# A change to a kernel

A Trainium2 kernel in Tile. Each change is traced through the code before it is run; then its result is given, and at the end why.

## The inputs

From the reference program:

~~~python
D_MODEL = 1024
BATCH = 1
SEQ = 512
DEPTH = 2
GRID_W = 64
CTX_LEN = 256
N_MIXERS = 3
EPS = 1e-6
N_HEADS = 16
N_KV_HEADS = 4
HEAD_DIM = D_MODEL // N_HEADS
Q_PER_KV = N_HEADS // N_KV_HEADS
QKV_DIM = (N_HEADS + 2 * N_KV_HEADS) * HEAD_DIM
ROPE_THETA = 10000.0
Q_BLOCK = 128
POOL_WINDOWS = (2, 4, 8, 16)
POOL_GROUP = D_MODEL // len(POOL_WINDOWS)
SSM_D_INNER = 2 * D_MODEL
SSM_HEAD_DIM = 64
SSM_HEADS = SSM_D_INNER // SSM_HEAD_DIM
SSM_GROUPS = 4
SSM_HPG = SSM_HEADS // SSM_GROUPS
SSM_STATE = 128
SSM_CONV = 4
SSM_CHUNK = 128
SSM_GN = SSM_GROUPS * SSM_STATE
SSM_CONV_DIM = SSM_D_INNER + 2 * SSM_GN
SSM_IN_DIM = SSM_D_INNER + SSM_CONV_DIM + 2 * SSM_HEADS
DT_MIN = 0.001
DT_MAX = 0.1
MOE_GROUPS = 4
MOE_EXPERTS_PER_GROUP = 8
MOE_EXPERTS = MOE_GROUPS * MOE_EXPERTS_PER_GROUP
MOE_TOPK = 2
MOE_HIDDEN = 512
MOE_BLOCK = 256
N_ATTN_LAYERS = (DEPTH + 2) // N_MIXERS
N_POOL_LAYERS = (DEPTH + 1) // N_MIXERS
N_SSM_LAYERS = DEPTH // N_MIXERS
~~~

The reference program's inputs, by name, type and shape:

~~~text
x: float32 [1, 512, 1024]
c: float32 [1, 1024]
ctx: float32 [1, 256, 1024]
c_ctx: float32 [1024]
w_ada: float32 [2, 1024, 6144]
b_ada: float32 [2, 6144]
norm_mix_g: float32 [2, 1024]
norm_ffn_g: float32 [2, 1024]
final_norm_g: float32 [1024]
attn_w_qkv: float32 [1, 1024, 1536]
attn_w_o: float32 [1, 1024, 1024]
attn_q_norm_g: float32 [1, 64]
attn_k_norm_g: float32 [1, 64]
pool_w: float32 [1, 4, 256, 256]
pool_scale: float32 [1, 1024]
ssm_w_in: float32 [0, 1024, 5184]
ssm_conv_w: float32 [0, 4, 3072]
ssm_conv_b: float32 [0, 3072]
ssm_dt_bias: float32 [0, 2, 32]
ssm_a_log: float32 [0, 2, 32]
ssm_d: float32 [0, 2, 32]
ssm_norm_g: float32 [0, 2048]
ssm_w_out: float32 [0, 2048, 1024]
moe_w_router_group: float32 [2, 1024, 4]
moe_w_router_expert: float32 [2, 1024, 32]
moe_w_gate_up: float32 [2, 32, 1024, 1024]
moe_w_down: float32 [2, 32, 512, 1024]
~~~

## The kernel

This version passes the check below. Parts that the changes do not touch are left out, as marked.

~~~python
from collections import deque
from contextlib import ExitStack
import numpy as np
import concourse.bass as bass
import concourse.tile as tile
from concourse import bacc, mybir
from concourse.bass import ds
from concourse.bass_utils import run_bass_kernel_spmd
F32 = mybir.dt.float32
F32R = mybir.dt.float32r
BF16 = mybir.dt.bfloat16
I32 = mybir.dt.int32
# ... lines 13 to 16 left out
D = 1024
KD = D // 128
SEQ = 512
NT = SEQ // 128
CTX = 256
NC_ = CTX // 128
NKEY = SEQ + CTX
# ... lines 24 to 80 left out
class Stream:
# ... lines 82 to 86 left out
    def add(self, src, shape, key=None):
# ... lines 88 to 98 left out
    def get(self, *key):
        while True:
            for n, (k, t) in enumerate(self.ready):
                if not key or k == key:
                    del self.ready[n]
                    return t
            self.fill(max(self.limit, self.out + 1))
    def done(self, n=1):
        self.out -= n
        self.fill()
# ... lines 109 to 119 left out
    def tile(self, shape, dt, tag=None, name=None, bufs=None):
        tag = self.names.get(tag, tag)
        return self.pool.tile(shape, dt, tag=tag, name=name, bufs=self.bufs[tag])
# ... lines 123 to 126 left out
    def tile(self, shape, dt, tag=None, name=None, bufs=None):
        self.n[tag] += 1
        return self.tiles[tag][self.n[tag] % len(self.tiles[tag])]
class Kernel:
# ... lines 131 to 167 left out
        self.xt = [self.big([128, 2, D], F32, "x") for _ in range(2)]
        for j in range(NT):
            self.nc.sync.dma_start(self.x(j), self.a["x"][j * 128:(j + 1) * 128])
    def x(self, j):
        return self.xt[j // 2][:, j % 2]
    def load_consts(self):
# ... lines 174 to 193 left out
        self.cols = cp.tile([128, 144], F32, name="cols")
# ... lines 195 to 205 left out
    def plan_stream(self):
        a = self.a
        st = self.st = Stream(self.nc, self.s8)
# ... lines 209 to 266 left out
    def ada_begin(self, ps, i, b, tag="ada"):
# ... lines 268 to 270 left out
    def ada_part(self):
# ... lines 272 to 280 left out
        if self.ada_k == 4 * KD:
            self.ada_rows = self.sm.tile([128, 512], F32, name="ada_rows", bufs=1)
            nc.vector.tensor_copy(self.ada_rows, self.ada_ps)
    def ada_sums(self, i, b, other=()):
        nc = self.nc
        acc = self.big([128, 2048], F32, "acc")
        self.acc.append(acc)
        for k in range(KD):
            w = self.st.get("ada", i, b, k)
            for j in range(4):
                q = slice(j * 512, (j + 1) * 512)
                if k in other:
                    nc.scalar.activation(w[:, q] if k else acc[:, q], w[:, q], AF.Copy, scale=self.cond[:, k, 0:1])
# ... lines 294 to 299 left out
                if j == 3:
                    self.st.done()
                yield
    def ada_sums2(self, i, b):
        nc = self.nc
        acc = self.big([128, 2048], F32, "acc")
        self.acc.append(acc)
        for k in range(KD):
            w = self.st.get("ada", i, b, k)
            u, v = slice(0, ADA_CUT), slice(ADA_CUT, 2048)
            if k:
                nc.vector.scalar_tensor_tensor(acc[:, u], w[:, u], self.cond[:, k, 0:1], acc[:, u], op0=ALU.mult, op1=ALU.add)
                nc.scalar.activation(w[:, v], w[:, v], AF.Copy, scale=self.cond[:, k, 0:1])
                nc.gpsimd.tensor_tensor(acc[:, v], acc[:, v], w[:, v], op=ALU.add)
            else:
                nc.vector.tensor_scalar(acc[:, u], w[:, u], self.cond[:, k, 0:1], None, op0=ALU.mult)
                nc.scalar.activation(acc[:, v], w[:, v], AF.Copy, scale=self.cond[:, k, 0:1])
            self.st.done()
            yield
    def ada_total(self, i, b, no_dve=False):
# ... lines 320 to 325 left out
        rows = self.sm.tile([128, 512], F32, name="ada_rows", bufs=1)
        (nc.scalar.copy if no_dve else nc.vector.tensor_copy)(rows, p)
        return lambda: self.ada_place(i, b, rows, no_dve=no_dve)
    def ada_some(self, n):
        for _ in range(n):
            k = next(self.ada, None)
            if k is None:
                return
            if k == 0:
                self.ada_begin(self.ps, 0, 1)
# ... lines 336 to 343 left out
    def ada_place(self, i, b, rows, tag="tr", no_dve=False):
        nc = self.nc
        eng = nc.gpsimd if no_dve else nc.vector
        if b:
            q = slice(64 * (b - 1), 64 * b)
            eng.tensor_tensor(self.gates[q], self.gates[q], rows[q], op=ALU.add)
# ... lines 350 to 353 left out
        gains = {1: self.cols[:, 16 + 8 * i:24 + 8 * i], 4: self.cols[:, 32 + 8 * i:40 + 8 * i]}
        tv = lambda z: z.rearrange("p (j n) -> p n j", j=2)
        for m in (2 * b, 2 * b + 1):
            if m in (2, 5):
                continue
            for cond in range(2 if (i == 0 and m < 2) else 1):
                t = self.cp.tile([128, KD], F32, name=f"mod{i}{m}{cond}")
                j0 = 2 * (m % 2)
                bias = self.cols[:, 48 + 48 * i + 8 * m:56 + 48 * i + 8 * m]
# ... lines 363 to 366 left out
                eng.tensor_tensor(tv(t), src, tv(bias), op=ALU.add)
# ... lines 368 to 370 left out
    def row_bcast(self, bank, m, g, eng=None):
        nc = self.nc
        for h in range(2):
# ... lines 374 to 376 left out
            (nc.scalar.copy if eng is nc.scalar else nc.vector.tensor_copy)(g[:, h * 512:(h + 1) * 512], p)
    def rstd_steps(self, r, ss, first, name):
        nc, sm, n = self.nc, self.sm, r.shape[1]
        v, t = (sm.tile([128, n], F32, name=name + z) for z in "vt")
        nc.vector.scalar_tensor_tensor(v, ss, 1.0 / D, first, op0=ALU.mult, op1=ALU.add)
        nc.scalar.activation(r, v, AF.Sqrt)
        yield
        nc.vector.reciprocal(r, r)
        nc.vector.tensor_mul(t, r, r)
        nc.vector.tensor_mul(t, t, v)
        nc.vector.tensor_scalar(t, t, -0.5, 1.5, op0=ALU.mult, op1=ALU.add)
        nc.vector.tensor_mul(r, r, t)
        yield
    def rstd_of(self, ss, n, d, name, fill=None):
        nc, sm = self.nc, self.sm
        v = sm.tile([128, n], F32, name=name + "v")
        nc.vector.tensor_scalar(v, ss, 1.0 / d, EPS, op0=ALU.mult, op1=ALU.add)
        r = sm.tile([128, n], F32, name=name + "r")
# ... lines 395 to 398 left out
        t = sm.tile([128, n], F32, name=name + "t")
# ... lines 400 to 404 left out
    def sumsq(self, xs, outs):
        nc = self.nc
        ss = self.sm.tile([128, len(xs)], F32, name="ss")
        for j, x in enumerate(xs):
            junk = outs[j]
            if j % 2 == 0:
                nc.scalar.activation(junk, x, AF.Square, accum_out=ss[:, j:j + 1])
            else:
                nc.vector.scalar_tensor_tensor(junk, x, 1.0, x, op0=ALU.mult, op1=ALU.mult, accum_out=ss[:, j:j + 1])
        return ss
    def big(self, shape, dt, name):
        return self.s8.tile(shape, dt, tag="s8", name=name)
    def split(self, w, hi, lo, eng=None):
        self.nc.scalar.activation(hi, w, AF.Copy)
        (eng or self.nc.vector).tensor_tensor(lo, w, hi.bitcast(F32), op=ALU.subtract)
    def weight_parts(self, *key, engs=(None,)):
        whl, steps = {}, []
        def step(h, k):
            if k == 0:
                w = self.st.get(*key, h)
                for part in range(2):
                    whl[part, h] = self.big([128, 4, 512], F32R, "whl")
                whl[h] = w
            self.split(whl[h][:, k], whl[0, h][:, k], whl[1, h][:, k], engs[k % len(engs)])
            if k == 3:
                self.st.done()
        return whl, deque(lambda h=h, k=k: step(h, k) for h in range(2) for k in range(4))
    def matmul3(self, p, lhs, whl, ks=range(KD), half=None):
        for k in ks:
            if half and k == KD // 2:
                half()
            for n, (pa, pb) in enumerate(((0, 0), (0, 1), (1, 0))):
                self.nc.tensor.matmul(p, lhs(pa, k), whl[pb, k // 4][:, k % 4], start=(k + n == 0), stop=(k == KD - 1 and n == 2))
    def attention_layer(self, sa):
# ... lines 439 to 443 left out
        self.ps = Banks(pool(sa, "psA", 1, space=PSUM), {"o": 1, "ada": 1}, {"lg": "ada"})
# ... lines 445 to 448 left out
        with ExitStack() as s2:
            self.pp = pool(s2, "P", 2)
            self.attend()
    def project(self, s1):
        nc, a, st, pool, sm, ps, ps3 = self.nc, self.a, self.st, self.pool, self.sm, self.ps, self.ps3
        ap = self.ap
        tp = pool(s1, "tmpA", 1)
        rest = self.big([128, 6 * NT * HD + 256], F32, "rest")
# ... lines 457 to 465 left out
        self.ada_begin(ps, 0, 0)
        st.fill(KD + 2)
        self.load_x()
        st.limit = 3
# ... lines 470 to 476 left out
        xn = [self.big([128, 2, D], F32, "xn") for _ in range(3)]
        xnj = lambda j: xn[j // 2][:, j % 2]
        def square(js, n, eng, ss):
            x, o = self.xc[:, js[n] - NT] if js[n] >= NT else self.x(js[n]), xnj(js[n])
            if eng is nc.scalar:
                nc.scalar.activation(o, x, AF.Square, accum_out=ss[:, n:n + 1])
            else:
                nc.vector.scalar_tensor_tensor(o, x, 1.0, x, op0=ALU.mult, op1=ALU.mult, accum_out=ss[:, n:n + 1])
        def scale(js, n, eng, r):
            x, o = self.xc[:, js[n] - NT] if js[n] >= NT else self.x(js[n]), xnj(js[n])
            if eng is nc.scalar:
                nc.scalar.activation(o, x, AF.Copy, scale=r[:, n:n + 1])
            else:
                eng.tensor_scalar(o, x, r[:, n:n + 1], 0.0, op0=ALU.mult, op1=ALU.add)
        js = (4, 5)
        ss = sm.tile([128, 2], F32, name="ss2")
        square(js, 0, nc.scalar, ss)
        square(js, 1, nc.vector, ss)
        r = self.rstd_of(ss, 2, D, "n2")
        scale(js, 0, nc.vector, r)
        scale(js, 1, nc.scalar, r)
        hT, ph = {}, {}
        def h_turn(cond, k):
# ... lines 500 to 502 left out
            else:
                if k % 2 == 0:
                    ph["c"] = ps3.tile([128, 512], F32, tag="mm", name="ph") if k < 6 else ps.tile([128, 512], F32, tag="o", name="ph")
# ... lines 506 to 509 left out
        def h_make(cond, k):
            tg = f"q{k % 3 + 1}"
            h32 = tp.tile([128, 512], F32, tag=tg, bufs=2, name="h32")
            if cond == 0:
                if k % 4 == 0:
                    for part in range(2):
                        hT[part, k // 4] = self.big([128, 4, SEQ], F32R, "hT")
# ... lines 517 to 520 left out
            for z in range(1 + cond):
                A, B = (self.AB[0, m, cond][:, k + z:k + z + 1] for m in (1, 0))
                nc.scalar.activation(h32[:, z * w:(z + 1) * w], ph.pop((cond, k + z)), AF.Identity, bias=B, scale=A)
            nc.vector.tensor_copy(hi, h32)
            (nc.vector if k % 4 < 2 else nc.gpsimd).tensor_tensor(lo, h32, hi.bitcast(F32), op=ALU.subtract)
        for k in range(KD):
            h_turn(1, k)
        for _ in range(4 * KD):
# ... lines 529 to 531 left out
        ss = sm.tile([128, NT], F32, name="ss4")
        for _ in range(4):
            work.popleft()()
        self.ada_end()
        for part in range(2):
            hT[part, 2] = self.big([128, KD, CTX], F32R, "hTc")
        for z in range(4):
            h_make(1, 2 * z)
            for _ in range((0, 1, 1, 2)[z]):
                work.popleft()()
            if z >= 2:
                square(js, 2 * z - 4, nc.scalar, ss)
                square(js, 2 * z - 3, nc.vector, ss)
        r = self.rstd_of(ss, NT, D, "n4")
        for j, eng in enumerate((nc.scalar, nc.gpsimd, nc.vector, nc.gpsimd)):
            scale(js, j, eng, r)
        heads = lambda z: z.rearrange("p (h d) -> p h d", d=HD)
        def product(ch, j, whl, half=None):
            p = self.ps3.tile([128, 512], F32, tag="mm", name="pmm")
            if j < NT:
                self.matmul3(p, lambda z, k: hT[z, k // 4][:, k % 4, j * 128:(j + 1) * 128], whl, half=half)
            else:
                self.matmul3(p, lambda z, k: hT[z, 2][:, k, (j - NT) * 128:(j - NT + 1) * 128], whl, half=half)
            return p
        def turned(ch, j, p, meanwhile):
            nh, tab = (8, tabs["q"]) if ch < 2 else (NKV, tabs["k"])
            w = nh * HD
            sq = tp.tile([128, 512], F32, tag="q2", name="sq", bufs=2)
            nc.scalar.activation(sq[:, :w], p[:, :w], AF.Square)
            placed()
            if self.v is None:
                self.v = self.big([128, NT + NC_, NKV * HD], F32, "v")
            if ch == 2:
                nc.scalar.activation(self.v[:, j], p[:, 256:512], AF.Copy)
            ss = sm.tile([128, nh], F32, name=f"ssh{nh}")
            nc.vector.tensor_reduce(ss, heads(sq[:, :w]), axis=AX, op=ALU.add)
            r = self.rstd_of(ss, nh, HD, f"h{nh}", meanwhile)
# ... lines 569 to 580 left out
        def parted(ch, j, q3, q2, eng=nc.vector):
            if q2 is not None:
                q = q3 if eng is nc.vector else rest[:, 128:128 + 8 * HD].rearrange("p (h d) -> p h d", d=HD)
                eng.tensor_tensor(q, q3, q2, op=ALU.add)
                q3 = q
            hl = ap.tile([128, 8, 2, HD], F32R, name="hl")
            if eng is nc.gpsimd:
                eng.tensor_copy(hl[:, :, 0], q3)
                eng.tensor_tensor(hl[:, :, 1], q3, hl[:, :, 0].bitcast(F32), op=ALU.subtract)
            elif ch < 2:
                self.split(q3, hl[:, :, 0], hl[:, :, 1])
            else:
                self.split(q3[:, :, None, :].to_broadcast([128, NKV, 2, HD]), hl[:, :NKV], hl[:, NKV:])
            return ch, j, hl
        def place(ch, j, hl):
            tok = slice(j * 128, (j + 1) * 128)
            if self.kT is None:
                self.kT = [self.big([128, 2, NKEY], F32R, "kT") for _ in range(4)]
            if ch < 2 and j == 0:
                self.qT[ch] = [self.big([128, 4, SEQ], F32R, "qT") for _ in range(2)]
            for h4 in range(2):
# ... lines 602 to 604 left out
                if ch < 2:
                    later.append((self.qT[ch][h4][:, :, tok], pt.rearrange("p (h t) -> p h t", h=4)))
                else:
                    for kp in range(2):
                        later.append((self.kT[2 * kp + h4][:, :, tok],
                                      pt[:, kp * 256:(kp + 1) * 256].rearrange("p (h t) -> p h t", h=2)))
        later = []
        def placed():
            while later:
                nc.scalar.activation(*later.pop(0), AF.Copy)
        def make_tabs():
            nc.gpsimd.tensor_copy(self.tri_b, rest[:, :128])
            p = ps3.tile([128, 512], F32, tag="tr", name="pc")
            nc.tensor.transpose(p[:, :48], rows1, self.ident[:48, :48])
            nc.vector.tensor_copy(self.cols[:, 96:], p[:, :48])
# ... lines 620 to 628 left out
        def others(n, work):
            def meanwhile():
                if n - 2 in P2:
                    P3[n - 2] = parted(*P2.pop(n - 2))
# ... lines 633 to 648 left out
        for n, (ch, j) in enumerate(seq):
# ... lines 650 to 653 left out
            half = {1: lambda: chunks((3, 4, 5), range(3))}.get(n)
            P1[n] = ch, j, product(ch, j, whl, half)
# ... lines 656 to 665 left out
        hl = parted(*P2.pop(N - 1), nc.gpsimd)
        self.last = lambda: (place(*hl), placed())
        nc.scalar.activation(sm.tile([128, 1], F32, name="warm", bufs=1), self.ones[:, 0:1], AF.Exp)
        self.ada_some(ADA_FIRST)
    def attend(self):
        nc, st, sm, ps, ps3 = self.nc, self.st, self.sm, self.ps, self.ps3
        NK = NT + NC_
        steps = [(kp, qt, gp, kvl) for kp in range(2) for qt in range(NT) for gp in range(2) for kvl in range(2)]
        P, pT, o, S, mx, total, R, over = {}, {}, {}, {}, {}, {}, {}, []
        def scores(n):
            kp, qt, gp, kvl = steps[n]
            P[n] = self.pp.tile([128, 2, NKEY], F32, name="P")
            for g in range(2):
                s = S[n, g] = ps3.tile([128, 1024], F32, tag="S", name="S")
                for n0, n1 in ((0, 512), (512, NKEY)):
                    for part in range(2):
                        nc.tensor.matmul(s[:, n0:n1], self.qT[kp][kvl][:, 2 * gp + g, qt * 128:(qt + 1) * 128],
                                         self.kT[2 * kp + part][:, kvl, n0:n1], start=(part == 0), stop=(part == 1))
                m = mx[n, g] = sm.tile([128, 1], F32, name="mx", bufs=4)
                nc.vector.tensor_reduce(m, s[:, :NKEY], axis=AX, op=ALU.max, negate=True)
        def expo(n):
            _, _, gp, kvl = steps[n]
            if n % 4 == 0:
                total[n // 4] = sm.tile([128, 4, 2], F32, name="total")
            for g in range(2):
                nc.scalar.activation(P[n][:, g], S.pop((n, g))[:, :NKEY], AF.Exp, bias=mx[n, g],
                                     accum_out=total[n // 4][:, 2 * gp + g, kvl:kvl + 1])
        def turn(n, c2):
            if c2 == 0:
                pT[n] = self.big([128, NK, 256], F32, "pT")
            pt = ps3.tile([128, 2, 256], F32, tag="PT", name="PT")
            for cc in range(2):
                for g in range(2):
                    c = 2 * c2 + cc
                    nc.tensor.transpose(pt[:, cc, g * 128:(g + 1) * 128], P[n][:, g, c * 128:(c + 1) * 128], self.ident)
            return pT[n][:, 2 * c2:2 * c2 + 2], pt
        def values(n, cs):
            kp, qt, gp, _ = steps[n]
            if gp == 0 and cs[0] == 0:
                o[n // 4] = ps.tile([128, 512], F32, tag=("o", "ada")[n // 4 % 2], name="o")
# ... lines 706 to 710 left out
            if gp == 1 and cs[-1] == NK - 1:
                over.append(n // 4)
# ... lines 713 to 718 left out
        def inverse(q):
            s = total.pop(q)
            nc.vector.reciprocal(s, s)
            t = self.ap.tile([128, 2, 512], F32, tag="hl", name="on") if q < 7 else self.pp.tile([128, 2, NKEY], F32, name="P")[:, :, :512]
            nc.gpsimd.tensor_copy(t[:, 0].rearrange("p (g e d) -> p g e d", g=4, e=2), s[:, :, :, None].to_broadcast([128, 4, 2, HD]))
            R[q] = t
        def turn_inverse(q):
            t = R[q]
            r = ps.tile([128, 512], F32, tag=("ada", "o")[q % 2], name="r")
# ... lines 728 to 730 left out
        self.ssh = [sm.tile([128, NT], F32, name=f"ssx{h}", bufs=1) for h in range(2)]
        def half_square(j):
            o = self.ap.tile([128, 2, 512], F32, tag="hl", name="ot")
            nc.scalar.activation(o[:, 0], self.x(j)[:, :512], AF.Square, accum_out=self.ssh[0][:, j:j + 1])
        N = len(steps)
        sums = self.ada_sums2(0, 2), self.ada_sums2(1, 0), self.ada_sums(1, 1, (1,))
        out = {}
        for n in range(N + 3):
            if n < N:
                if n % 8 == 0:
                    self.ohl[n // 16, n // 8 % 2] = self.big([128, 2, 4, SEQ // 2], F32R, "ohl")
# ... lines 742 to 744 left out
            if 0 < n <= N:
                d = [turn(n - 1, c2) for c2 in range(2)]
                nc.scalar.activation(*d[0], AF.Copy)
                nc.vector.tensor_copy(*d[1])
            if n < N:
                expo(n)
                for _ in range(int(n not in ADA_REST) if n < 24 else 1 + n % 2):
                    next(sums[n // 12])
# ... lines 753 to 769 left out
            if N - 9 < n < N:
                st.limit = 2
# ... lines 772 to 789 left out
            if n >= N:
                self.out_add(0, n - N, out.pop(n - N))
                half_square(n - N)
                for _ in range(4):
                    if work:
                        work.popleft()()
                for _ in range(ADA_LAST[n - N]):
                    next(sums[2])
        nc.scalar.activation(sm.tile([128, 1], F32, name="warm", bufs=1), self.ones[:, 0:1], AF.Sqrt)
        st.fill(8)
        self.out_add(0, 3, out.pop(3))
        half_square(3)
        self.w2, self.sums = w2, sums[2]
    def norm_attended(self):
        nc, st, sm, mp, pm, w2 = self.nc, self.st, self.sm, self.mp, self.pm, self.w2
# ... lines 805 to 808 left out
        def turn(j, h):
# ... lines 810 to 813 left out
            t[j, h] = mp.tile([128, 512], F32, tag="scat" if n % 3 else "aT", name="xT", bufs=2 if n % 3 else 1)
            n += 1
            nc.scalar.copy(t[j, h], p)
        def add(j, p):
            sl = slice(512, 1024)
            u = mp.tile([128, 512], F32, name="act")
            nc.vector.tensor_mul(u, p, self.gw[:, 0, sl])
            nc.vector.tensor_tensor(self.x(j)[:, sl], self.x(j)[:, sl], u, op=ALU.add)
            u = mp.tile([128, 512], F32, name="act")
            nc.scalar.activation(u, self.x(j)[:, sl], AF.Square, accum_out=self.ssh[1][:, j:j + 1])
        def norm(j, fill=None):
            ss = sm.tile([128, 1], F32, name="ss1")
            nc.vector.tensor_add(ss, self.ssh[0][:, j:j + 1], self.ssh[1][:, j:j + 1])
            r.append(self.rstd_of(ss, 1, D, f"n1{j}", fill))
        OH = mp.tile([128, NT, 256], F32R, name="OH")
        banks, hl = {}, {}
        low = lambda j, k: self.norm_low(j, r[j], *hl[j], k)
        def zeros(k, tag):
            banks[k] = pm.tile([128, 512], F32, tag=tag, name="pga")
            nc.tensor.matmul(banks[k], self.tri_b[:, 0:1].to_broadcast([128, 128]), self.ones_b[:, 0:1].to_broadcast([128, 512]),
                             start=True, stop=False)
        def gather(k, js, parts=range(2)):
            for z in range(2):
                for j in js:
                    for part in parts:
                        nc.tensor.matmul(banks[k][:, z * 256:(z + 1) * 256],
                                         self.parts[part][j // 2][:, j % 2, (k + z) * 128:(k + z + 1) * 128], OH[:, j], start=False,
                                         stop=(z == 1 and j == NT - 1 and part == 1))
        def product(j, ks, p):
            self.matmul3(p, lambda z, k: self.ohl[k // 4, j // 2][:, z, k % 4, j % 2 * 128:(j % 2 + 1) * 128], w2, ks)
        for j in range(NT):
            p = pm.tile([128, 512], F32, tag="gu"[j % 2], name="po")
# ... lines 846 to 855 left out
            if j > 1:
                self.choose(slice(0, 2) if j == 2 else slice(2, 3))
            product(j, range(cut, KD), p)
            add(j, p)
            if j == 1:
                st.fill(10)
            if j < NT - 1:
                norm(j, (lambda: low(j - 1, 0)) if j else None)
                if j:
                    low(j - 1, 1)
            for _ in range(ADA_LAST[3 + j]):
                next(self.sums)
        st.fill(12)
# ... lines 869 to 877 left out
        norm(3, lambda: low(2, 0))
# ... lines 879 to 881 left out
        low(2, 1)
        self.one_hot_tile(OH, 0, 2)
        self.add_shift(3, r[3])
        self.choose(slice(3, 4))
# ... lines 886 to 891 left out
        low(3, 0)
# ... lines 893 to 896 left out
        low(3, 1)
        self.spread_two()
        xe = self.big([128, KD, 256], F32, "xe")
# ... lines 900 to 913 left out
    def prepare_out(self):
        self.gw = self.big([128, 2, D], F32, "gw")
        self.row_spread(0, self.gw[:, 0])
        self.nc.sync.dma_start(self.gw[:, 1, :NWR], self.a["w_router"][0])
    def row_spread(self, n, to):
        self.nc.sync.dma_start(to, bass.AP(tensor=self.row.tensor, offset=self.row.offset + n * D, ap=[[0, 128], [1, D]]))
# ... lines 920 to 925 left out
    def out_add(self, n, j, p):
        nc = self.nc
        sl = slice(n * 512, (n + 1) * 512)
# ... lines 929 to 931 left out
    def router(self, i, dst):
# ... lines 933 to 946 left out
        self.bw = self.sm.tile([128, NG + NE], F32, name="bw", bufs=1)
# ... lines 948 to 950 left out
    def norm_begin(self):
        self.parts = [[], []]
        self.L = self.sm.tile([128, NT, NG + NE], F32, name="L", bufs=1)
        self.lg = self.bank("lg")
    def norm_high(self, j, r):
        if j % 2 == 0:
            for z in range(2):
                self.parts[z].append(self.big([128, 2, D], F32R, "xnp"))
        hi, lo = (self.parts[z][j // 2][:, j % 2] for z in range(2))
        self.nc.scalar.activation(in_two(hi), by_two(self.x(j)), AF.Copy, scale=r)
        return hi, lo
    def norm_low(self, j, r, hi, lo, k):
        self.nc.vector.scalar_tensor_tensor(in_two(lo)[:, :, k], by_two(self.x(j))[:, :, k], r, in_two(hi.bitcast(F32))[:, :, k],
                                            op0=ALU.mult, op1=ALU.subtract)
    def split_norm(self, j, r, y=None):
        nc = self.nc
        hi, lo = self.norm_high(j, r)
        if y is None:
            for k in range(2):
                self.norm_low(j, r, hi, lo, k)
        else:
            nc.scalar.activation(in_two(y), by_two(self.x(j)), AF.Copy, scale=r)
            nc.gpsimd.tensor_tensor(lo, y, hi.bitcast(F32), op=ALU.subtract)
# ... lines 974 to 981 left out
    def route_begin(self):
        mp = self.mp
        t = lambda shape, name, dt=F32: mp.tile([128] + shape, dt, name="r_" + name)
# ... lines 985 to 993 left out
        self.pr = self.pm.tile([128, 512], F32, tag="t", name="pr")
# ... lines 995 to 1029 left out
    def rank(self, js):
# ... lines 1031 to 1035 left out
        q = slice(js.start, js.stop)
# ... lines 1037 to 1044 left out
    def spread_two(self):
        for c in range(2):
            self.spread(self.oh[c], self.oh8[c], slice(0, NT))
    def route(self):
        self.route_begin()
        self.choose(slice(0, NT))
# ... lines 1051 to 1053 left out
    def shares(self):
        nc, mp, v = self.nc, self.mp, self.nc.vector
        t = lambda shape, name, dt=F32: mp.tile([128] + shape, dt, name="r_" + name)
        G, top = self.L[:, :, 0:NG], self.top
        pg = t([NT, NG], "pg")
        v.tensor_tensor(pg, G, self.m4[:, :, None].to_broadcast([128, NT, NG]), op=ALU.subtract)
# ... lines 1060 to 1074 left out
        v.tensor_tensor(whl[:, 1], w, whl[:, 0].bitcast(F32), op=ALU.subtract)
        return whl
    def slots(self):
        nc, mp, pm, v = self.nc, self.mp, self.pm, self.nc.vector
        t = lambda shape, name, dt=F32: mp.tile([128] + shape, dt, name="r_" + name)
# ... lines 1080 to 1082 left out
        pw = pm.tile([128, 512], F32, tag="c", name="pw")
        tmp = t([NT, NE], "tmp")
        for c in range(2):
# ... lines 1086 to 1088 left out
            ro = mp.tile([128, NT, 128], F32R, tag="scat", name="ro", bufs=2)
# ... lines 1090 to 1101 left out
        for e in range(2):
            q = slice(64 * e, 64 * e + 64)
            v.tensor_copy(self.sinv[q], sl[q, 0, e::2])
            v.tensor_tensor(self.sw[q], sl[q, 1, e::2], sl[q, 2, e::2], op=ALU.add)
    def gather(self, i, k, OH, n, xe):
        nc, pm = self.nc, self.pm
        p = pm.tile([128, 512], F32, tag="t" if k % 2 else "ga", name="pga")
        z = 0
        for j in range(NT):
            for part in range(2):
                nc.tensor.matmul(p[:, :n], self.parts[part][j // 2][:, j % 2, k * 128:(k + 1) * 128], OH[:, j], start=(z == 0),
# ... lines 1113 to 1115 left out
    def modulated(self, i, k, p, xe):
# ... lines 1117 to 1120 left out
        else:
            nc.scalar.activation(xe, p, AF.Identity, bias=B[:, k:k + 1], scale=A[:, k:k + 1])
    def up(self, xe, off, weights, after=lambda k: None):
        nc, mp, pm = self.nc, self.mp, self.pm
        pg = pm.tile([128, 512], F32, tag="g", name="pgate")
        pu = pm.tile([128, 512], F32, tag="u", name="pup")
# ... lines 1127 to 1133 left out
        act = mp.tile([128, 512], F32, name="act")
# ... lines 1135 to 1137 left out
    def turn_act(self, act):
        nc, mp, pm = self.nc, self.mp, self.pm
        pt = pm.tile([128, 512], F32, tag="g", name="paT")
        for j in range(4):
            nc.tensor.transpose(pt[:, j * 128:(j + 1) * 128], act[:, j * 128:(j + 1) * 128], self.ident)
        aT = mp.tile([128, 4, 128], F32, name="aT")
        nc.scalar.activation(aT.rearrange("p a b -> p (a b)"), pt, AF.Copy)
        return aT
    def down(self, aT, weights, w, gf, after=lambda k: None):
        nc, mp, pm = self.nc, self.mp, self.pm
        py = [pm.tile([128, 512], F32, tag="y", name="py") for _ in range(2)]
        for j in range(4):
            wd = weights(j)
            for h in range(2):
                for e in range(2):
                    nc.tensor.matmul(py[h][64 * e:64 * e + 64], aT[:, j, 64 * e:64 * e + 64], wd[e][:, h * 512:(h + 1) * 512],
                                     start=(j == 0), stop=(j == 3), tile_position=(0, 64 * e))
            after(j)
        y = self.big([128, 2, D], F32R, "y")
        y = [y[:, :, h * 512:(h + 1) * 512] for h in range(2)]
        for h in range(2):
            self.gated(py[h], w, gf, h, y[h])
        for h in range(2):
            nc.vector.tensor_tensor(y[h][:, 1], py[h], y[h][:, 0].bitcast(F32), op=ALU.subtract)
        return y
    def gated(self, py, w, gf, h, y):
        nc = self.nc
        nc.vector.scalar_tensor_tensor(py, py, w, gf[:, h * 512:(h + 1) * 512], op0=ALU.mult, op1=ALU.mult)
        nc.scalar.activation(y[:, 0], py, AF.Copy)
    def scatter(self, inv):
        P = self.mp.tile([128, SEQ], F32R, name="scat", bufs=2)
        self.nc.vector.tensor_scalar(P, self.iota, inv, None, op0=ALU.is_equal)
        return P
    def combine(self, P, y, h, tags=("c",)):
        nc, pm = self.nc, self.pm
        def unit(j):
            p = pm.tile([128, 512], F32, tag=tags[j % len(tags)], name="pc")
            for part in range(2):
                nc.tensor.matmul(p, P[:, j * 128:(j + 1) * 128], y[:, part], start=(part == 0), stop=(part == 1))
            xs = self.x(j)[:, h * 512:(h + 1) * 512]
            nc.vector.tensor_add(xs, xs, p)
# ... lines 1179 to 1230 stand in the diff
    def overflow(self, i, gf):
        nc, tc, mp, a = self.nc, self.tc, self.mp, self.a
        rko = mp.tile([128, NT, NE], F32, name="r_tmp")
        banks, self.pm = self.pm, Fixed(self.pm)
        pm = self.pm
        wts = self.big([128, 2, D], F32, "wo")
        nc.vector.tensor_copy(rko, self.rk)
        n = nc.values_load(self.fullest[0:1, 0:1], min_val=0, max_val=SEQ, skip_runtime_bounds_check_because="a count of tokens")
        with tc.For_i(CAP, n, CAP):
            nc.vector.tensor_scalar(rko, rko, -float(CAP), None, op0=ALU.add)
            whl = self.shares()
            with tc.For_i(0, NPAIR, 1) as p:
                rp = mp.tile([128, NT, 2], F32, name="rp")
                nc.vector.tensor_copy(rp, rko[:, :, ds(2 * p, 2)])
                wp = mp.tile([128, NT, 8], F32R, name="wp")
                tw = mp.tile([128, 2, NT, 2], F32, name="tw")
                for z in range(2):
                    for c in range(2):
                        nc.vector.tensor_tensor(tw[:, c], self.oh[c][:, :, ds(2 * p, 2)],
                                                whl[:, z, c].bitcast(F32)[:, :, None].to_broadcast([128, NT, 2]), op=ALU.mult)
                    nc.vector.tensor_tensor(wp[:, :, 2 * z:2 * z + 2], tw[:, 0], tw[:, 1], op=ALU.add)
                nc.vector.tensor_copy(wp[:, :, 4:8], self.tcol[:, :, None].to_broadcast([128, NT, 4]))
                OH = mp.tile([128, NT, 128], F32R, tag="scat", name="OHo", bufs=2)
                for j in range(NT):
                    nc.vector.tensor_tensor(OH[:, j].rearrange("p (e s) -> p e s", e=2),
                                            self.iota[:, None, 0:CAP].to_broadcast([128, 2, CAP]),
                                            rp[:, j, :, None].to_broadcast([128, 2, CAP]), op=ALU.is_equal)
                pw = pm.tile([128, 512], F32, tag="t", name="pwo")
                for j in range(NT):
                    nc.tensor.matmul(pw[:, 0:8], OH[:, j], wp[:, j], start=(j == 0), stop=(j == NT - 1))
                s = mp.tile([128, 8], F32, name="so")
                nc.vector.tensor_copy(s, pw[:, 0:8])
                w = mp.tile([128, 1], F32, name="wo")
                for e in range(2):
                    q = slice(64 * e, 64 * e + 64)
# ... lines 1266 to 1269 left out
                def load(name, k):
                    q = slice(k // 2 * 256, (k // 2 + 1) * 256)
# ... lines 1272 to 1274 left out
                y = self.down(self.turn_act(act), lambda k: load("moe_w_down", k), w, gf)
                P = self.scatter(s[:, 4:5])
                for h in range(2):
                    for unit in self.combine(P, y[h], h):
                        unit()
        self.pm = banks
# ... lines 1281 to 1284 left out
    def one_hot(self, g):
        OH = self.mp.tile([128, NT, 256], F32R, name="OH")
# ... lines 1287 to 1289 left out
    def moe(self, i, late, then=lambda: None, first=None, later=iter(())):
        nc, st = self.nc, self.st
        gf = self.fw[:, 0]
        xe, OH = ({0: first}, {}) if first is not None else ({}, {0: self.one_hot(0)})
        def gather(g, k):
            if k == 0:
                xe[g] = self.big([128, KD, 256], F32, "xe")
            self.gather(i, k, OH[g], 256, xe[g][:, k])
        self.overflow(i, gf)
        early = self.slots()
        st.fill(RING + 2)
        hold, comb = {}, []
        def up_weights(p, k):
            if p in ENDS:
                t = st.get()
                return t[:, 0], t[:, 1]
            if k % 2 == 0:
                hold[0] = [st.get(), st.get()]
            return hold[0][0][:, k % 2], hold[0][1][:, k % 2]
        def down_weights(k):
            if k % 2 == 0:
                hold[0] = [st.get(), st.get()]
            return hold[0][0][:, k % 2], hold[0][1][:, k % 2]
        def used(p, k):
            if p == 0:
                next(early, None)
                if k in (4, 6):
                    next(later, None)
            if p in ENDS:
                st.done()
            elif k % 2:
                st.done(2)
        for k in range(KD if first is None else 0):
            gather(0, k)
        st.limit -= 2
        for p in range(NPAIR):
# ... lines 1326 to 1329 left out
            for _ in early:
# ... lines 1331 to 1340 left out
            aT = self.turn_act(act)
            for unit in turns or comb[6:]:
                unit()
            if p in (NPAIR - 3, NPAIR - 2):
                next(late, None)
            w, inv = self.sw[:, p:p + 1], self.sinv[:, p:p + 1]
            if p == NPAIR - 1:
                nc.scalar.activation(self.sm.tile([128, 1], F32, name="warm", bufs=1), self.rk[:, 0, 0:1], AF.Sqrt)
                return self.last_down(aT, w, gf, inv, then)
            y = self.down(aT, down_weights, w, gf, lambda k: k % 2 and st.done(2))
            P = self.scatter(inv)
            comb = [unit for h in range(2) for unit in self.combine(P, y[h], h)]
    def prepare_pool(self):
        nc, a = self.nc, self.a
        gw = self.gw = self.big([128, 2, D], F32, "gw")
        pw = self.pw = self.big([128, 8, 256], F32, "pw")
# ... lines 1357 to 1367 left out
    def scaled(self, norms, outs):
        nc = self.nc
        engs = nc.vector, None, nc.vector, nc.gpsimd
        for j, r in norms:
            if engs[j] is None:
                nc.scalar.activation(outs[j], self.x(j), AF.Copy, scale=r)
            else:
                engs[j].tensor_scalar(outs[j], self.x(j), r, 0.0, op0=ALU.mult, op1=ALU.add)
    def pool_layer(self, norms):
        nc, mp, pm, st, sm, pw = self.nc, self.mp, self.pm, self.st, self.sm, self.pw
        xn = [self.big([128, 2, D], F32, "xn") for _ in range(2)]
        xnj = [xn[j // 2][:, j % 2] for j in range(NT)]
        self.ada_begin(pm, 1, 2, "ga")
        def ada(n):
            for _ in range(4 * n):
# ... lines 1383 to 1387 left out
        def turned(k):
            ab = self.big([128, 3, SEQ + 2 * PAD], F32, "pab")
# ... lines 1390 to 1392 left out
            p = pm.tile([128, 512], F32, tag=("y", "c")[k // 2 % 2], name="pt")
            for j in range(NT):
                nc.tensor.transpose(p[:, j * 128:(j + 1) * 128], xnj[j][:, k * 128:(k + 1) * 128], self.ident)
            nc.scalar.activation(h[:, PAD:PAD + SEQ], p, AF.Identity, bias=B[:, k:k + 1], scale=A[:, k:k + 1])
            return ab
        cur, diff = {}, {}
        def sums(k, ab, eng):
            g = k // 2
            h, c, other = (ab[:, z] for z in range(3))
            eng.tensor_tensor(c[:, 1:], h[:, 1:], h[:, :-1], op=ALU.add)
            w, lo, hi = 2, 1, SEQ + 2 * PAD
            while w < WINDOWS[g]:
                o = w // 2
                eng.tensor_tensor(other[:, lo + o:hi - o], c[:, lo:hi - 2 * o], c[:, lo + 2 * o:hi], op=ALU.add)
                c, other, w, lo, hi = other, c, 2 * w, lo + o, hi - o
            for e, t0 in ((0, PAD), (8, PAD + SEQ - 8)):
                eng.tensor_tensor(c[:, t0:t0 + 8], c[:, t0:t0 + 8], self.edge[:, 16 * g + e:16 * g + e + 8], op=ALU.mult)
            cur[k] = c, other
        def less(k, ab):
            q = slice(PAD, PAD + SEQ)
            c, diff[k] = cur.pop(k)
            nc.vector.scalar_tensor_tensor(diff[k][:, q], c[:, q], 1.0 / WINDOWS[k // 2], ab[:, 0, q], op0=ALU.mult,
                                           op1=ALU.subtract)
        def project(g):
            ps = []
            for jj in range(2):
                p = pm.tile([128, 2, 256], F32, tag=(("g", "u"), ("y", "t"))[g % 2][jj], name="pp")
                for j in range(2):
                    for z in range(2):
                        nc.tensor.matmul(p[:, j], diff[2 * g + z][:, PAD + (2 * jj + j) * 128:PAD + (2 * jj + j + 1) * 128],
                                         pw[:, 2 * g + z], start=(z == 0), stop=(z == 1))
                ps.append(p)
            return g, ps
        ss = sm.tile([128, NT, 4], F32, name="ss16")
        def added(g, ps):
            q = slice(g * 256, (g + 1) * 256)
            for jj in range(2):
                xs = self.xt[jj][:, :, q]
                nc.vector.tensor_add(xs, xs, ps[jj])
                for j in (2 * jj, 2 * jj + 1):
                    junk = mp.tile([128, 256], F32, name="act")
                    nc.scalar.activation(junk, self.x(j)[:, q], AF.Square, accum_out=ss[:, j, g:g + 1])
        xT = []
        def turn(k, tag, eng):
            if not xT:
                xT.extend(self.big([128, 4, 512], F32, "xT") for _ in range(2))
            p = pm.tile([128, 512], F32, tag=tag, name="pb")
            for j in range(NT):
                nc.tensor.transpose(p[:, j * 128:(j + 1) * 128], self.x(j)[:, k * 128:(k + 1) * 128], self.ident)
            (nc.scalar.copy if eng is nc.scalar else nc.vector.tensor_copy)(xT[k // 4][:, k % 4], p)
# ... lines 1443 to 1451 left out
        sums(7, ab[7], nc.gpsimd)
        sums(5, ab[5], nc.gpsimd)
        for k in (0, 1):
            sums(k, ab[k], nc.vector)
# ... lines 1456 to 1460 left out
        sums(3, ab[3], nc.gpsimd)
        sums(6, ab[6], nc.vector)
        less(6, ab.pop(6))
        less(7, ab.pop(7))
        added(*p0)
# ... lines 1466 to 1468 left out
        sums(4, ab[4], nc.vector)
        less(4, ab.pop(4))
        less(5, ab.pop(5))
        added(*p3)
        p2 = project(2)
        sums(2, ab[2], nc.vector)
# ... lines 1475 to 1478 left out
        added(*p2)
# ... lines 1480 to 1482 left out
        added(*p1)
# ... lines 1484 to 1488 left out
        turn(4, "y", nc.vector)
        turn(5, "c", nc.scalar)
        logits(0, 1, 6, 7)
        st4 = sm.tile([128, NT], F32, name="ss4")
        nc.vector.tensor_reduce(st4, ss, axis=AX, op=ALU.add)
        r = self.rstd_of(st4, NT, D, "n4")
        y = []
        def parted(j):
            if j % 2 == 0:
                y.append(self.big([128, 2, D], F32, "y"))
            self.split_norm(j, r[:, j:j + 1], y[j // 2][:, j % 2])
        parted(0)
        turn(2, "y", nc.vector)
        turn(3, "c", nc.scalar)
        logits(4, 5, 2, 3)
        for j in range(NT):
            self.add_shift(j, r[:, j:j + 1])
        st.fill(RING + 1)
        for j in range(1, NT):
            parted(j)
        self.fw = self.gw
        self.row_bcast(self.bank, 5, self.fw[:, 0], nc.scalar)
    def row_load(self, name, rows):
        for h in range(2):
            self.nc.sync.dma_start(rows(h), self.a[name].rearrange("(h n) -> h n", h=2)[h:h + 1])
    def prepare_final(self):
        self.gn = self.big([128, D], F32, "gn")
        self.row_load("final_norm_g", lambda h: self.gates[32 * h:32 * h + 1])
        yield
        self.row_bcast(self.bank, 2, self.gn)
    def gained(self):
        self.xg = [self.big([128, 512], F32, "xg") for _ in range(NT)]
        for j in range(NT):
            self.nc.gpsimd.tensor_tensor(self.xg[j], self.x(j)[:, :512], self.gn[:, :512], op=ALU.mult)
# ... lines 1523 to 1533 stand in the diff
         "norm_mix_g": f("norm_mix_g"), "norm_ffn_g": f("norm_ffn_g"), "final_norm_g": f("final_norm_g"),
         "attn_w_qkv": f("attn_w_qkv")[0], "attn_q_norm_g": f("attn_q_norm_g")[0], "attn_k_norm_g": f("attn_k_norm_g")[0],
         "pool_w": f("pool_w")[0], "pool_scale": f("pool_scale")[0],
         "moe_w_gate_up": f("moe_w_gate_up"), "moe_w_down": f("moe_w_down")}
    wo = f("attn_w_o")[0].reshape(2, 2, QPK, HD, D).transpose(1, 3, 0, 2, 4)
    a["attn_w_o"] = np.ascontiguousarray(wo.reshape(128, KD, D))
    wr = np.zeros((2, 128, NWR), np.float32)
    wk = wr[:, :, :KD * (NG + NE)].reshape(2, 128, KD, NG + NE)
    wk[..., :NG] = f("moe_w_router_group").reshape(2, KD, 128, NG).transpose(0, 2, 1, 3)
    wk[..., NG:] = f("moe_w_router_expert").reshape(2, KD, 128, NE).transpose(0, 2, 1, 3)
    wr[:, :, :KD * (NG + NE)] = wk.reshape(2, 128, -1)
    a["w_router"] = wr
    a["consts"] = make_consts()
    return a
def program(a, stop=None):
    nc = bacc.Bacc("TRN2", target_bir_lowering=False, num_devices=1)
    aps = {n: nc.dram_tensor(f"in_{n}_dram", v.shape, mybir.dt.from_np(v.dtype), kind="ExternalInput").ap() for n, v in a.items()}
    out = nc.dram_tensor("out_0_dram", (SEQ, D), F32, kind="ExternalOutput").ap()
    with tile.TileContext(nc) as tc:
        Kernel(tc, aps, out, stop).build()
    return nc
def kernel(**inputs):
    a = lay_out(inputs)
    nc = program(a)
    r = run_bass_kernel_spmd(nc, [{f"in_{n}_dram": v for n, v in a.items()}], core_ids=[0])
    return r.results[0]["out_0_dram"].reshape(1, SEQ, D)
~~~

## The check

Each version is built for the chip and then run in the instruction-level simulator with its race detector on. The run must end, and the outputs must be finite and agree with the reference within bounds. A version can fail by a data race, a semaphore race, a deadlock, NaN or inf, wrong values, a read of memory that it has not written, or a refusal by the build. The simulator fills memory that was never written with NaN and refuses most reads of bytes that still belong to an earlier tile. Tile gives a tile its slot at its first write; tiles of one tag take their slots in the order in which the code first writes them, while other ready work may be reordered; a deadlock over slots is found when the kernel is built. The race detector takes semaphore waits and drains, with what follows from them, as order. Queue order serves between TensorE's matmuls and transposes, except in the row-tile case below; on another engine it does not order a compute instruction's write after an earlier compute instruction's read, whatever the distance. It also counts as data races, when nothing orders them, two engines on one PSUM bank and 32-partition quadrant, reads included; two matmuls from different row tiles of one tiling mode into one bank and quadrant; and two Pool instructions in which different Q7 cores both read or both write the same 16 partitions, the cores being counted from each operand's start partition. A wait on an engine's compute instruction covers its earlier compute instructions. Most reads of SBUF or PSUM bytes last written under another tensor's name are refused, padding included.

## Change 1, to the kernel above

~~~diff
--- before.py
+++ after.py
@@ -1179,52 +1179,92 @@
         return [lambda j=j: unit(j) for j in range(NT)]
     def last_down(self, aT, w, gf, inv, after):
         nc, mp, pm, st = self.nc, self.mp, self.pm, self.st
-        ss = [self.sm.tile([128, NT], F32, name=f"sq{h}") for h in range(2)]
+        cols = (0, 512), (512, 768), (768, 1024)
+        ss = [self.sm.tile([128, NT], F32, name=f"sq{z}") for z in range(3)]
         P = self.scatter(inv)
-        py = [pm.tile([128, 512], F32, tag="y", name="py") for _ in range(2)]
-        y = [self.big([128, 2, 512], F32R, "y") for _ in range(2)]
-        def products(h, q):
-            wd = st.get()
+        py = [pm.tile([128, 512], F32, tag=t, name="py") for t in "yyt"]
+        y = [self.big([128, 2, b - a], F32R, "y") for a, b in cols]
+        wds = []
+        def products(z, q):
+            a, b = cols[z]
+            if z < 2:
+                wds.append(st.get())
+            wd = wds[q + 2 * (z > 0)][:, :, :, a % 512:a % 512 + b - a]
             for j in range(2):
                 for e in range(2):
-                    nc.tensor.matmul(py[h][64 * e:64 * e + 64], aT[:, 2 * q + j, 64 * e:64 * e + 64], wd[:, e, j],
+                    nc.tensor.matmul(py[z][64 * e:64 * e + 64, :b - a], aT[:, 2 * q + j, 64 * e:64 * e + 64], wd[:, e, j],
                                      start=(q + j == 0), stop=(q + j == 2), tile_position=(0, 64 * e))
-            st.done()
-        def parted(h):
-            self.gated(py[h], w, gf, h, y[h])
-            nc.vector.tensor_tensor(y[h][:, 1], py[h], y[h][:, 0].bitcast(F32), op=ALU.subtract)
-        def added(h, then=None):
-            ps = [pm.tile([128, 512], F32, tag=t, name="pc") for t in ("c", "g", "c", "u")]
+            if z != 1:
+                st.done()
+        def high(z):
+            a, b = cols[z]
+            p = py[z][:, :b - a]
+            nc.vector.scalar_tensor_tensor(p, p, w, gf[:, a:b], op0=ALU.mult, op1=ALU.mult)
+            nc.scalar.activation(y[z][:, 0], p, AF.Copy)
+        def low(z):
+            a, b = cols[z]
+            nc.vector.tensor_tensor(y[z][:, 1], py[z][:, :b - a], y[z][:, 0].bitcast(F32), op=ALU.subtract)
+        def sums(z, p, j):
             for part in range(2):
-                for j in range(NT):
-                    nc.tensor.matmul(ps[j], P[:, j * 128:(j + 1) * 128], y[h][:, part], start=(part == 0), stop=(part == 1))
-            for j in range(NT):
-                xs = self.x(j)[:, h * 512:(h + 1) * 512]
-                nc.vector.tensor_add(xs, xs, ps[j])
-                nc.scalar.activation(mp.tile([128, 512], F32, name="act"), xs, AF.Square, accum_out=ss[h][:, j:j + 1])
-                if then:
-                    then(j)
-        products(0, 0)
-        products(0, 1)
-        parted(0)
-        products(1, 0)
-        added(0)
+                nc.tensor.matmul(p, P[:, j * 128:(j + 1) * 128], y[z][:, part], start=(part == 0), stop=(part == 1))
+        def square(z, j, eng=None):
+            a, b = cols[z]
+            xs, o = self.x(j)[:, a:b], mp.tile([128, 512], F32, name="act")[:, :b - a]
+            if eng is nc.vector:
+                nc.vector.scalar_tensor_tensor(o, xs, 1.0, xs, op0=ALU.mult, op1=ALU.mult, accum_out=ss[z][:, j:j + 1])
+            else:
+                nc.scalar.activation(o, xs, AF.Square, accum_out=ss[z][:, j:j + 1])
+        def half(p, j):
+            xs = self.x(j)[:, :512]
+            nc.vector.tensor_add(xs, xs, p)
+            square(0, j)
+        def quarter(z, p, jj):
+            xs = self.xt[jj][:, :, slice(*cols[z])]
+            nc.vector.tensor_add(xs, xs, p)
+        for q in range(2):
+            products(0, q)
+        high(0)
+        low(0)
+        for q in range(2):
+            products(1, q)
+        high(1)
+        ps = [pm.tile([128, 512], F32, tag=t, name="pc") for t in ("c", "g", "c", "u")]
+        for j in range(NT):
+            sums(0, ps[j], j)
+        for q in range(2):
+            products(2, q)
+        half(ps[0], 0)
+        low(1)
+        for j in range(1, NT):
+            half(ps[j], j)
         after()
-        products(1, 1)
-        parted(1)
+        high(2)
+        pq = {}
+        for z, tags in ((1, ("ga", "y")), (2, ("c", "g"))):
+            for jj in range(2):
+                p = pq[z, jj] = pm.tile([128, 2, 256], F32, tag=tags[jj], name="pc")
+                for j in range(2):
+                    sums(z, p[:, j], 2 * jj + j)
+        quarter(1, pq[1, 0], 0)
+        low(2)
+        quarter(1, pq[1, 1], 1)
+        for j in range(NT):
+            square(1, j)
         nc.vector.tensor_scalar(ss[0], ss[0], 1.0 / D, EPS, op0=ALU.mult, op1=ALU.add)
         r = [self.sm.tile([128, 2], F32, name=f"nr{z}") for z in range(2)]
-        steps = [self.rstd_steps(r[z], ss[1][:, 2 * z:2 * z + 2], ss[0][:, 2 * z:2 * z + 2], f"n{z}") for z in range(2)]
-        def then(j):
-            if j == 2:
-                next(steps[0])
-        added(1, then)
+        steps = []
+        for jj in range(2):
+            quarter(2, pq[2, jj], jj)
+            if jj == 0:
+                nc.vector.scalar_tensor_tensor(ss[0], ss[1], 1.0 / D, ss[0], op0=ALU.mult, op1=ALU.add)
+            square(2, 2 * jj)
+            square(2, 2 * jj + 1, nc.vector)
+            q = slice(2 * jj, 2 * jj + 2)
+            steps.append(self.rstd_steps(r[jj], ss[2][:, q], ss[0][:, q], f"n{jj}"))
+            next(steps[jj])
         def norms():
-            next(steps[0])
-            next(steps[1])
             for z in range(2):
-                if z:
-                    next(steps[1])
+                next(steps[z])
                 for j in range(2):
                     yield 2 * z + j, r[z][:, j:j + 1]
         return norms()
@@ -1523,11 +1563,10 @@
     def final(self, norms):
         nc = self.nc
         for j, r in norms:
-            o = [self.big([128, 512], F32, "o") for _ in range(2)]
-            nc.scalar.activation(o[0], self.xg[j], AF.Copy, scale=r)
-            nc.vector.scalar_tensor_tensor(o[1], self.x(j)[:, 512:], r, self.gn[:, 512:], op0=ALU.mult, op1=ALU.mult)
-            for h in range(2):
-                nc.sync.dma_start(self.out[j * 128:(j + 1) * 128, h * 512:(h + 1) * 512], o[h])
+            o = self.big([128, D], F32, "o")
+            nc.scalar.activation(o[:, :512], self.xg[j], AF.Copy, scale=r)
+            nc.vector.scalar_tensor_tensor(o[:, 512:], self.x(j)[:, 512:], r, self.gn[:, 512:], op0=ALU.mult, op1=ALU.mult)
+            nc.sync.dma_start(self.out[j * 128:(j + 1) * 128], o)
 def lay_out(inputs):
     f = lambda n: np.ascontiguousarray(np.asarray(inputs[n]))
     a = {"x": f("x")[0], "c": f("c")[0], "ctx": f("ctx")[0], "c_ctx": f("c_ctx"), "w_ada": f("w_ada"), "b_ada": f("b_ada"),
~~~

### Trace

1. Hunks in order.
 - `last_down` setup: `ss` becomes three tiles `sq0..sq2`. `py` becomes three PSUM tiles (tags y, y, t). `y` becomes three s8 tiles of 512, 256 and 256 columns. `wds` keeps the stream tiles.
 - `products` takes a column group z. `parted` splits into `high` and `low`. `added` becomes `sums`, `half`, `quarter` and `square`. Banks c, g, c, u then ga, y, c, g are used.
 - The tail moves `after()`, accumulates the squares in three terms, and drives `rstd_steps` once per jj before `norms`.
 - `final`: two `[128, 512]` tiles and two DMAs per j become one `[128, D]` tile and one DMA.

2. Does each group meet the right weights? Old fetch order was (h,q) = (0,0), (0,1), (1,0), (1,1). New: z=0 appends entries 0 and 1, z=1 appends 2 and 3, and z=2 appends nothing. Index `q + 2 * (z > 0)` gives 0,1 / 2,3 / 2,3. Columns `a % 512` are 0:512, then 0:256, then 256:512, which are model columns 0:512, 512:768 and 768:1024. The old `wd[:, e, j]` supplied 512 columns, so the four-index slice fits a [128, 2, 2, 512] tile.

3. Are stream tiles counted back once, and not too early? `if z != 1: st.done()` fires twice for z=0 and twice for z=2: four gets, four dones. Entries 2 and 3 stay counted through z=1, and their last reads in `products(2, q)` are traced before each done. A `get` with nothing ready calls `self.fill(max(self.limit, self.out + 1))`, so holding two does not starve it.

4. Accumulation flags in `products`. For q=0, j=0 start is true; for q=1, j=1 `q + j == 2` gives stop; the two middle steps have neither. The halves e=0 and e=1 write partitions 0:64 and 64:128, which are different quadrants. The Trainium skill's PSUM page confines a first matmul's bit clearing to the bank and the quadrants written, so e=1 does not disturb e=0. Row position is 0 for both, so there is no row-tile conflict. Each z has its own bank.

5. PSUM supply. `down` holds two y tiles, and the old `added` held c, g, c, u with all four groups open, so y and c each have at least two buffers. With g, u, t and ga that fills the eight banks. New order by tag:
 - y: py[0], py[1], then pq[1,1], which takes py[0]'s bank after `low(0)` has read it; `low(0)` needs nothing later.
 - t: py[2], after earlier t users such as `gather`.
 - c: ps[0], ps[2], then pq[2,0], which waits for `half(ps[0], 0)`.
 - g: ps[1], after paT is copied out; then pq[2,1], which waits for `half(ps[1], 1)`.
 - u: ps[3], after the gate product has read pu.
 - ga: pq[1,0]; the printed gathers release it on evacuation, and the next printed claim is `ada_begin(pm, 1, 2, "ga")` in `pool_layer`. Users in the omitted lines cannot be seen.
 Every wait points to work that comes earlier in the code, so no cycle appears.

6. Two groups in one bank: `p[:, j]` in pq puts j=0 in columns 0:256 and j=1 in 256:512. `sums` issues both parts of j=0 before j=1 starts. The second start clears the first's bits, not its data, and no later matmul adds to j=0. The sums stay whole.

7. Could s8 slots lock? y[1] may wait for y[0], whose last readers, `sums(0, ...)`, need neither y[1] nor `high(1)`. y[2] is written after `after()`. If slots are short it can wait for y[1], whose readers `sums(1, ...)` need `low(1)` and free banks, none depending on y[2]. At `after()` the old code still had one weight to consume; here all four weights are consumed by then. Stream refills stay under the limit. One more y tile may be live at `high(2)`, and it can be served by y[1]'s release. The resident count is in omitted lines, so exact spare slots cannot be totalled.

8. Operand legality. `high` writes `p` in place on VectorE with one PSUM tensor, w as pointer scalar and gf in SBUF; output is fp32. ScalarE then writes `y[z][:, 0]` as float32r. `low` reads one PSUM operand and one SBUF operand. `quarter` adds `[128, 2, 256]` from `self.xt[jj][:, :, slice]` to a PSUM tile of the same shape. The VectorE `square` has the form used by `sumsq`, accumulator included. No GpSimd operand is in PSUM.

9. Are values added to the right tokens and columns? `sums(z, p[:, j], 2 * jj + j)` takes the P columns of token tile 2jj+j, and `xt[jj][:, j]` is x(2jj+j). For jj=1, j=1 this is tile 3. z=1 adds columns 512:768, z=2 adds 768:1024 and `half` adds 0:512: each column once. `gf[:, a:b]` uses absolute columns, matching the old per-half slice.

10. Does `after()` see what it saw? Formerly it followed `added(0)`, with the first half of x final and gf still needed. It now follows all four `half` calls, and gf is still read by `high(2)`. If it is `gained`, it reads `x(j)[:, :512]` only, which is final. The actual callback is passed in omitted lines.

11. The normalisation sums. All four `square(0, j)` precede `ss[0] = ss[0] / D + EPS`; all four `square(1, j)` precede the `ss[1]` term. That term is added once, under `jj == 0`, over all four columns, before the first `rstd_steps` reads ss[0]. For jj=0 columns 0 and 1 of ss[2] are written by the two squares; for jj=1, columns 2 and 3. Does the uninitialised half of ss[2] get read? `q = slice(2 * jj, 2 * jj + 2)` confines the read to written columns. `v = ss/D + first` completes the mean with EPS once.

12. Generator steps: one `next` writes v and the square root; `next(steps[z])` in `norms` performs the reciprocal and correction up to the second yield, before r is handed out. There is no third `next`, so no StopIteration. Tokens come as 0, 1, 2, 3.

13. `act` scratch: the 256-column slices are only written. `sq2` adds 32 bytes per buffer of small space, negligible.

14. `final`: o is 4 KiB per partition in an 8 KiB slot. ScalarE writes columns 0:512 and VectorE 512:1024, so the whole tile is written before the DMA reads it. Both writers are tracked by Tile. The destination row slice is [128, 1024]. Slot demand falls from eight tiles to four.

15. Weighing. No printed line shows a fault. The riskiest new access is pq[1,1] on tag y in py[0]'s bank, closed by `low(0)` being traced well before it. The residual doubt is an unseen holder of ga or t, or a tight s8 count. The forecast is that the version will end cleanly with matching values.

Verdict before the run: it passes the check (chance of passing: 86 in 100).

### Result

The version read memory that it had not written, or went out of bounds.

~~~text
RuntimeError: Attempt to read data for sbuf tensor y_6652 (id: 805) accessed memory that's potentially conflicting with
  - wt_6522 (line 94, 
~~~

## Trying a fix

The message refuses a read for y_6652 (id 805), because its bytes may belong to wt_6522; line 94 is given for wt_6522, and the text is cut there. `last_down` writes `y[z][:, 0]` in `high` and `y[z][:, 1]` in `low`, and `sums` reads both with `part` 0 and 1. The new `pq` loop issues `sums` for z=1 and z=2, but `low(2)` comes only after the loop. Thus four matmuls with `part == 1` read `y[2][:, 1]` before any write; likely the slot still holds a stream weight. Tile orders conflicting accesses by program order, so it cannot move the write ahead. A repair must write the low half before the first `sums(2, ...)`. Placing `quarter(1, pq[1, 0], 0)` and `low(2)` between the two groups keeps their VectorE order. `low(0)` and `low(1)` already precede their sums.

~~~diff
--- before.py
+++ after.py
@@ -1242,10 +1242,11 @@
         pq = {}
         for z, tags in ((1, ("ga", "y")), (2, ("c", "g"))):
+            if z == 2:
+                quarter(1, pq[1, 0], 0)
+                low(2)
             for jj in range(2):
                 p = pq[z, jj] = pm.tile([128, 2, 256], F32, tag=tags[jj], name="pc")
                 for j in range(2):
                     sums(z, p[:, j], 2 * jj + j)
-        quarter(1, pq[1, 0], 0)
-        low(2)
         quarter(1, pq[1, 1], 1)
         for j in range(NT):
~~~

Both halves of `y[2]` are now written before `sums(2, ...)` reads them, and Tile adds the wait from VectorE to TensorE. No tile, bank or byte is added. `pq[1, 0]` is complete when `quarter` reads it, and the banks of `pq[2, 0]` and `pq[2, 1]` still wait only for earlier `half` calls, so no cycle should arise. The remaining risk is a second fault hidden behind the refused read, likely in slots or banks held by unprinted lines; it looks small. Chance of passing: 90 in 100.

The patched version passed the check.

The patched version passed, which confirms that the missing order of `low(2)` before the z=2 sums was the only fault the check met; it was not run on a chip. The patch cures the fault and keeps the three column groups. It gives up only issuing the z=2 sums ahead of `low(2)`, whose result their part 1 needs anyway. `low(2)` directly after `high(2)` would also serve by the code.

## Why change 1 failed

The rule comes from the check: most reads of bytes still belonging to an earlier tile are refused. Tile derives dependencies from the order in which code is traced, so it adds no semaphore that makes a read wait for a write traced later; the write waits for the read instead.

A chip would be harmed too: by the code, old bytes multiplied by P would enter x columns 768:1024 in place of the low part (not run).

The original kernel was protected: `parted(h)` wrote both parts before `added(h)`.

The trace in hindsight. Step 9 checked the columns and tokens of `sums(z, p[:, j], 2 * jj + j)` but never asked who had written `y[2][:, 1]` by then. Step 6 traced the same matmuls for flags only; its "The sums stay whole" holds for the accumulation bits, but it did not ask whether part 1 had been written for z=2. Step 7 noted that the z=1 sums need `low(1)` and did not ask the same of z=2; step 8 checked only that `low` is legal. Step 15's "No printed line shows a fault" is therefore wrong, and its chosen risk, a PSUM bank, was beside the fault.

Listing the writers and readers of each half of `y` in printed order shows it: `high(0)`, `low(0)`, `high(1)`, the sums for z=0, `low(1)`, `high(2)`, all sums for z=1 and z=2, and only then `low(2)`. In the patched version `low(2)` stands between the sums for z=1 and those for z=2.

To carry over. When a change splits one helper into a high and a low writer and interleaves them with readers, list for each tile half the writer's place in the traced order against each reader's, for every loop value including the last; Tile cannot order a read after a write traced later.
